# A change to a kernel

A Trainium2 kernel in raw Bass. Each change is traced through the code before it is run; then its result is given, and at the end why.

## The inputs

From the reference program:

~~~python
D_MODEL = 1024
BATCH = 1
SEQ = 512
DEPTH = 2
N_MIXERS = 3
HEAD_DIM = 64
DIFF_HEADS = D_MODEL // (2 * HEAD_DIM)
ATTN_QBLOCK = 128
DIL_HEADS = D_MODEL // HEAD_DIM
DIL_PATTERNS = ((128, 1), (512, 4), (2048, 16))
DIL_QBLOCK = 64
RWKV_HEADS = D_MODEL // HEAD_DIM
DECAY_LORA = 64
AAA_LORA = 64
GATE_LORA = 128
MEM_LEN = 256
XATT_HEADS = 4
D_FF = 2816
CONV_WIDTH = 3
ALPHA = (2 * DEPTH) ** 0.25
BETA = (8 * DEPTH) ** -0.25
LN_EPS = 1e-5
GN_EPS = 64e-5
NEG_INF = -1e30
N_A = len(range(0, DEPTH, N_MIXERS))
N_B = len(range(1, DEPTH, N_MIXERS))
N_C = len(range(2, DEPTH, N_MIXERS))
DEPTH_2 = 1
CHUNK = 64
GLA_HEADS = 4
GLA_DK = 64
GLA_DV = 128
GLA_GATE_RANK = 16
GLA_TAU = 16.0
ATT_HEADS = 8
ATT_DH = 64
IDX_HEADS = 8
IDX_DH = 32
TOPK_MAX = 256
Q_BLOCK = CHUNK
REL_BUCKETS = 32
REL_MAX_DIST = 128
N_GROUPS = 4
EXPERTS_PER_GROUP = 8
N_EXPERTS = N_GROUPS * EXPERTS_PER_GROUP
EXPERT_TOPK = 2
D_EXPERT = 128
EPS = 1e-6
GLA_QK_W = GLA_HEADS * GLA_DK
def setup_inputs(seed=0):
    out = dict(first_inputs(seed))
    for name, value in second_inputs(seed + 1).items():
        if name != "x":
            out[name + "_2"] = value
    return out
def setup_inputs(seed=0):
    import zlib
    import numpy as np
    out = dict(_drawn_inputs(seed))
    spreads = {}
    factors = {'diff_lambda': 5.7,
     'diff_subln': 3.174,
     'ffn_conv_b': 3.189,
     'g_gla_2': 10.674,
     'g_q_2': 8.0,
     'g_k_2': 8.0,
     'b_rg_2': 26.809,
     'b_re_2': 17.576,
     'rel_bias_2': 4.168,
     'g_ffn_2': 2.86}
    for name, (base, spread) in spreads.items():
        noise = np.random.default_rng([zlib.crc32(name.encode()), seed]).standard_normal(out[name].shape)
        drawn = base * np.exp(spread * noise) if base else spread * noise
        out[name] = jnp.asarray(drawn.astype(out[name].dtype))
    for name, factor in factors.items():
        out[name] = (out[name] * factor).astype(out[name].dtype)
    return out
~~~

## The kernel

This version passes the check below. Parts that the changes do not touch are left out, as marked.

~~~python
import math
from contextlib import ExitStack
import numpy as np
import concourse.bass as bass
from concourse import mybir
F32 = mybir.dt.float32
F32R = mybir.dt.float32r
I32 = mybir.dt.int32
ALU = mybir.AluOpType
ACT = mybir.ActivationFunctionType
AX_X = mybir.AxisListType.X
P = 128
T = 512
TT = T // P
# ... lines 15 to 19 left out
UC = 256
# ... lines 21 to 35 left out
DIFF_SLOPES = [2.0 ** -(h + 1) for h in range(DIFF_H)]
SLOPES = [2.0 ** (-8.0 * (h + 1) / DIL_H) for h in range(DIL_H)]
# ... lines 38 to 42 left out
class Lin:
    def __init__(self, base, step=0, reg=None):
        self.base, self.step, self.reg = base, step, reg
    def __add__(self, k):
        return Lin(self.base + k, self.step, self.reg)
    def __mul__(self, k):
        return Lin(self.base * k, self.step * k, self.reg)
    def half(self):
        assert self.step % 2 == 0
        return Lin(self.base // 2, self.step // 2, self.reg)
    @property
    def v(self):
        return self.base if self.reg is None or self.step == 0 else self.reg * self.step + self.base
    def at(self):
        return slice(self.base, self.base + 1) if self.reg is None or self.step == 0 else bass.ds(self.v, 1)
# ... lines 58 to 94 left out
def program(nc, a, out):
    with ExitStack() as ctx:
        base = (nc.sbuf_base + 31) // 32 * 32
        def at(name, kb, shape, dt=F32):
            return nc.alloc_sbuf_tensor_at(name, shape, dt, offset=base + int(kb * 1024))
# ... lines 100 to 102 left out
        xh = at("xh", 16, [P, KC, T], F32R)
        xl = at("xl", 32, [P, KC, T], F32R)
# ... lines 105 to 120 left out
        A0 = 146
# ... lines 122 to 146 left out
        x_v = at("x_v", A0 + 32, [P, 2, D])
        x_q = at("x_q", 114, [P, KC, T])
        next_v = at("next_v", 110, [P, 2, 2, UC])
        x_pt = at("x_pt", A0 + 40, [P, 8, T])
        x_e = [at(f"x_e{n}", kb, [P, 4 * M]) for n, kb in enumerate((A0, A0 + 4, 106, 110))]
        f_c = at("f_c", A0, [P, 2, T])
        f_g = at("f_g", A0 + 4, [P, 2, T])
        f_y = at("f_y", A0 + 24, [P, 2, T])
        i_q = at("i_q", A0, [P, 2, T])
        i_k = at("i_k", A0 + 4, [P, T])
        i_mask_of = at("i_mask_of", A0 + 9, [P, TT * (TT + 1) // 2 * P])
        s_k = at("s_k", A0 + 14, [P, TT, T])
        s_q = at("s_q", A0 + 22, [P, TT, T])
        q_n4 = at("q_n4", A0 + 38, [P, 2, TT, T])
        s_v = at("s_v", A0 + 30, [P, TT, T])
        g_q = at("g_q", A0 + 38, [P, 2, T])
        g_k = at("g_k", A0 + 42, [P, TT, UC])
        g_v = at("g_v", A0 + 46, [P, TT, T])
        g_r = at("g_r", A0 + 30, [P, TT, T])
        g_a = at("g_a", 138, [P, TT, UC])
        g_d = at("g_d", 200, [P, TT, UC])
        g_dec = at("g_dec", 204, [P, 2, 8])
        walpha = at("walpha", 205, [P, UC])
        sm_t = at("sm_t", A0 + 14, [P, T])
        e_z = at("e_z", A0, [P, KC, T])
        e_tok = at("e_tok", A0 + 16, [P, TT, D])
        rt_t = at("rt_t", 110, [36, T])
        route = at("route", 112, [P, ROUTE])
        m_lg = at("m_lg", A0 + 48, [P, TT, 36])
        m_rb = at("m_rb", A0 + 48.75, [P, 36])
        m_tmp = at("m_tmp", A0 + 49, [P, TT, GROUPS, PER_GROUP])
        m_e = at("m_e", A0 + 49.5, [P, 5, TT, PER_GROUP])
        m_g = at("m_g", A0 + 50.25, [P, 16, TT])
        m_oh = at("m_oh", A0 + 50.5, [P, 3, TT, GROUPS])
        p_w = at("p_w", A0 + 50.75, [P, 192])
        p_row = at("p_row", A0 + 51.5, [P, TT], I32)
        p_group = at("p_group", A0 + 51.75, [P, 3], I32)
# ... lines 184 to 213 left out
        i_r = at("i_r", 142, [P, 2, T])
        ps = ctx.enter_context(nc.psum_tensor("ps", [P, 8, T], F32))
# ... lines 216 to 243 left out
        U_QI, U_SM, U_QA, U_KA, U_VA, U_RA, U_QB, U_KB, U_VB, U_GA, U_GB, U_BR, U_OUT, U_RT = (
# ... lines 245 to 249 left out
        drained = [sem("drained0"), sem("drained1")]
# ... lines 251 to 270 left out
        sm_done, wi_tr, wi_s, i_qk, i_relu, i_acc, i_cut, i_mask, i_edge = (
            sem(n) for n in ("sm_done", "wi_tr", "wi_s", "i_qk", "i_relu", "i_acc", "i_cut",
# ... lines 273 to 286 left out
        e_hi, e_lo, e_done, e_xtr, e_xhi, e_xlo, e_silu, e_prod, e_htr, e_hhi, e_hlo = (
            sem("e_" + n) for n in ("hi", "lo", "done", "xtr", "xhi", "xlo", "silu", "prod", "htr", "hhi", "hlo"))
# ... lines 289 to 295 left out
        def dil_units(pg, j):
# ... lines 297 to 301 left out
            group = pg // 2 + 1
            if pg % 2 == 0:
                return [(Lin(U_ATT[1] + first), None, 0, group)]
            return [(Lin(U_ATT[1] + first + k), None, k + 1, group) for k in range(2)]
# ... lines 306 to 365 left out
        def emptied(eng, u):
            eng.wait_ge(drained[slot_of(u)], (u.half() * 2 + 2).v)
# ... lines 368 to 383 left out
        def _(sp):
# ... lines 385 to 454 left out
            def dil_load(u, pg, p, group):
                if group is None:
                    pair(u, lqkv, 3 * p * D + pg * P, (3 * p + 1) * D + pg * P)
                else:
                    square(u, lqkv, (3 * p + 2) * D + group * UC)
            for n, unit in enumerate(dil_first()):
                dil_load(*unit)
# ... lines 462 to 470 left out
            for pg, j in DIL_STEPS:
                for unit in dil_units(pg, j):
                    dil_load(*unit)
# ... lines 474 to 479 left out
            square(Lin(U_QA), w_in, C_QA)
# ... lines 481 to 484 left out
            square(Lin(U_KA), w_in, C_KA)
# ... lines 486 to 494 left out
            for n, (u, col) in enumerate(((U_QB, C_QB), (U_KB, C_KB), (U_VB, C_VB))):
# ... lines 496 to 525 left out
            def expert_weights(v, group):
                kind, g, half = EXPERT_UNITS[v]
                m, first = v % RAWS, group * PER_GROUP + g % PAIRS * 2
# ... lines 529 to 640 left out
        def _(act):
            def high(u, n=UC):
                s = slot_of(u)
                if u.step == 0 and u.base >= UNITS:
                    return
                act.wait_ge(raw_in[s], (u.half() * 32 + 32).v)
                if u.base >= 2:
                    act.wait_ge(chunk_done, (u * 2 + -2).v)
                act.activation(wh[:, s, 0:4, 0:n], raw[:, s, 0:4, 0:n], ACT.Copy).then_inc(hi_done, 1)
                act.activation(wh[:, s, 4:8, 0:n], raw[:, s, 4:8, 0:n], ACT.Copy).then_inc(hi_done, 1)
            def bank(j):
                return ps[:, j]
            def done(u, j):
                act.wait_ge(chunk_done, (u * 2 + (j + 1)).v)
            def copy_half(u, j, dst, func=ACT.Copy, scale=1.0):
                done(u, j)
                act.activation(dst(j), bank(j), func, scale=scale).then_inc(drained[slot_of(u)], 1)
            def copy_out(u, dst, func=ACT.Copy, scale=1.0):
                copy_half(u, 0, dst, func, scale)
                high(u + 2)
                copy_half(u, 1, dst, func, scale)
# ... lines 662 to 664 left out
            for c in range(KC):
                act.wait_ge(rows_landed[c // 2], 16)
                act.activation(xh[:, c], X[:, c], ACT.Copy).then_inc(xh_ready, 1)
                if c == 1:
                    high(Lin(0))
            high(Lin(1))
# ... lines 671 to 673 left out
            act.activation(subln8, par[:, 0, R_SUBLN:R_SUBLN + 1], ACT.Copy, scale=1 - LAMBDA_INIT)
# ... lines 675 to 680 left out
            def diff_store(u, role, j):
                g = u.base // 3
                copy_half(u, j, lambda j: (d_q, d_k)[role][:, g % 2, j],
                          scale=1.0 if role else 1 / DIFF_SLOPES[2 * g + j])
            def diff_exp(n):
# ... lines 686 to 689 left out
                for c in range(2):
                    act.activation((d_e, d_e1)[c][:, n % 3], d_t[:, b, c], ACT.Exp, bias=negm[:, b, c:c + 1],
                                   scale=0.125 * DIFF_SLOPES[h], accum_out=sums[:, b, c:c + 1]).then_inc(d_exp, 1)
# ... lines 693 to 699 left out
            def diff_head(h, stage):
# ... lines 701 to 708 left out
                elif stage == 1:
# ... lines 710 to 712 left out
                    act.activation(ps[:, 3], mean[:], ACT.Exp, scale=-0.5).then_inc(d_ln, 1)
                else:
                    act.wait_ge(d_on, h + 1)
                    act.activation(ps[:, 3], t2[:, 0], ACT.Copy, scale=subln8).then_inc(d_z, 1)
                    act.wait_ge(d_z, h + 1)
                    act.activation(ah[:, h], ps[:, 3], ACT.Copy).then_inc(ah_ready, 1)
            def diff_step(n):
                if n < DIFF_ITEMS:
                    diff_exp(n)
                    for u, role, q in diff_units(n):
                        if q == 1 and role < 2:
                            diff_store(u, role, 0)
                        if q == 3:
                            done(u, 1)
                            high(u + 2)
# ... lines 728 to 735 left out
            for u in range(3):
                if u < 2:
                    diff_store(Lin(u), u, 0)
                done(Lin(u), 1)
                high(Lin(u + 2))
# ... lines 741 to 747 left out
            def dil_project(u, pg, p, group):
                if group is None:
                    copy_half(u, 0, lambda j: l_q[:, pg % 2, p], scale=inv_slope[:, pg:pg + 1])
                    done(u, 1)
                    high(u + 2)
                    copy_half(u, 1, lambda j: l_k[:, pg % 2, p])
                else:
                    done(u, 1)
                    high(u + 2)
            def dil_exp(n, hd):
                m = n % 2
                act.wait_ge(l_negm, 2 * n + hd + 1)
                act.activation(l_e(n, hd), l_e(n, hd), ACT.Exp, bias=negm[:, hd, m:m + 1],
                               scale=0.125 * SLOPES[2 * (n // TT) + hd], accum_out=sums[:, hd, m:m + 1]
# ... lines 762 to 770 left out
            def dil_step(n, units):
# ... lines 772 to 785 left out
                for k, (u, pg, p, group) in enumerate(units):
                    if k == 0 and group is None:
                        copy_half(u, 0, lambda j: l_q[:, pg % 2, p], scale=inv_slope[:, pg:pg + 1])
                    if k == 0 and n >= 2:
                        dil_copy(n - 2, 2)
                    done(u, 1)
                    high(u + 2)
                    if group is None:
                        copy_half(u, 1, lambda j: l_k[:, pg % 2, p])
                if not units:
                    dil_copy(n - 2, 2)
            def next_values_high(half):
                def after(k):
                    u = Lin(U_NEXT_MV[2 * half + k])
                    done(u, 1)
                    high(u + 2)
                return after
            def norm(n, g_row, b_row=None, keep=False, memory=None, values=None):
# ... lines 804 to 818 left out
                act.activation(ps[:, RSTD], rstd[:], ACT.Exp, scale=-0.5).then_inc(ln_act, 1)
                for c in range(KC):
# ... lines 821 to 828 left out
                    if b_row is None:
                        act.activation(z, t2[:, c % 2], ACT.Copy, scale=par[:, 0, g_row + c:g_row + c + 1]
                                       ).then_inc(z_ready, 1)
                    else:
                        act.activation(by_class, as_u_j(t2[:, c % 2]), ACT.Identity,
                                       scale=par[:, 0, g_row + c:g_row + c + 1],
# ... lines 835 to 840 left out
                    else:
                        act.activation(xh[:, c], z, ACT.Copy).then_inc(xh_ready, 1)
# ... lines 843 to 847 left out
            def square_one(u, k, n, j):
                c = k * 2 + j
                act.wait_ge(drained[slot_of(u)], (u.half() * 2 + (j + 1)).v)
                act.wait_ge(acc_q_done, (c + KC * min(n, 6)).v)
                act.activation(t2[:, j:j + 1], X[:, c.at(), :], ACT.Square).then_inc(sq_done, 1)
            def residual(u0, n, early=None):
                def body(u, k):
                    square_one(u, k, n, 0)
                    done(u, 1)
                    high(u + 2)
# ... lines 858 to 863 left out
                done(Lin(u0 + 3), 1)
                high(Lin(u0 + 5))
            def skip(u, k):
                done(u, 1)
                high(u + 2)
# ... lines 869 to 873 left out
            def after_attention(layer):
                n0 = n = 3 * layer
                u0 = U_WO[layer]
                for k in range(2):
                    square_one(Lin(u0 + k), Lin(k), n, 0)
                    done(Lin(u0 + k), 1)
                    high(Lin(u0 + k + 2))
# ... lines 881 to 883 left out
                done(Lin(u0 + 2), 1)
                high(Lin(u0 + 4))
                square_one(Lin(u0 + 2), Lin(2), n, 1)
                squares(Lin(u0 + 3), Lin(3), n)
                done(Lin(u0 + 3), 1)
                high(Lin(u0 + 5))
                u0 = U_MEM[layer]
                def memory_unit(k):
                    u = Lin(u0 + k)
                    done(u, 0)
                    act.activation(x_k[:, 2 * k], bank(0)[:, 0:M], ACT.Copy).then_inc(drained[slot_of(u)], 1)
                    done(u, 1)
                    high(u + 2)
                    act.activation(x_k[:, 2 * k + 1], bank(1)[:, 0:M], ACT.Copy).then_inc(drained[slot_of(u)], 1)
                norm(n, R_LNG + 8 * n, R_LNB + 8 * n, memory=memory_unit)
                def queries(u, k):
                    for j in range(2):
                        done(u, j)
                        if j == 1:
                            high(u + 2)
                        act.activation(x_q[:, (k * 2 + j).at(), :], ps[:, j:j + 1],
                                       ACT.Copy).then_inc(drained[slot_of(u)], 1)
                over(act, U_MQ[layer], 4, queries)
                def cross_exp(i):
                    act.wait_ge(x_negm, TT * layer + i + 1)
                    for h in range(4):
                        at_ = 2048 + 1024 * (i % 2) + h * M
                        act.activation(x_e[i][:, h * M:(h + 1) * M], flat[:, at_:at_ + M], ACT.Exp,
                                       bias=negm[:, i % 2, h:h + 1], scale=1 / 16,
# ... lines 913 to 918 left out
                def values_out(k):
                    if layer == 0:
                        done(Lin(U_MV + k), 1)
                        high(Lin(U_MV + k + 2))
# ... lines 923 to 938 left out
                for part, width in enumerate(HIDDEN_PARTS):
                    def hidden(u, k):
# ... lines 941 to 943 left out
                        done(u, 0)
                        act.activation(f_c[:, b], bank(0), ACT.Identity, scale=w1, bias=bias).then_inc(f_cd, 1)
                        act.wait_ge(drained[s], (u.half() * 2 + 1).v)
                        act.activation(f_g[:, b], f_c[:, b], ACT.Gelu).then_inc(f_gd, 1)
                        done(u, 1)
                        high(u + 2)
                        act.wait_ge(drained[s], (u.half() * 2 + 2).v)
# ... lines 951 to 963 left out
            for unit in dil_first():
                dil_project(*unit)
            for n, (pg, j) in enumerate(DIL_STEPS):
                dil_step(n, dil_units(pg, j))
            for n in range(len(DIL_STEPS) - 2, len(DIL_STEPS)):
                for turn in range(3):
                    dil_copy(n, turn)
            dil_high(KC - 1)
            after_attention(1)
            norm(6, R_GMIX)
            def unit(u, dst, func=ACT.Copy, scale=1.0):
                copy_out(Lin(u), dst, func, scale)
            def pairs_of(x):
                return lambda j: x[:, 2 * j:2 * j + 2, :].rearrange("p t n -> p (t n)")
            unit(U_QI, lambda j: i_q[:, j])
            s = U_SM % 2
            done(Lin(U_SM), 0)
            act.activation(sm_t[0:80, :], ps[0:80, 0, :], ACT.Copy).then_inc(sm_done, 1)
            done(Lin(U_SM), 1)
            high(Lin(U_SM + 2))
            act.activation(i_k[:], ps[:, 1], ACT.Copy).then_inc(drained[s], 1)
            act.sem_inc(drained[s], 1)
# ... lines 986 to 1000 stand in the diff
                    done(u, j)
                    if j == 1:
                        high(u + 2)
                    act.activation(g_v[:, 2 * j:2 * j + 2, k * UC:(k + 1) * UC],
                                   bank(j).rearrange("p (t n) -> p t n", t=2), ACT.Copy
                                   ).then_inc(drained[slot_of(u)], 1)
            for k in range(2):
                unit(U_RA + k, lambda j: g_r[:, 2 * k + j], ACT.Silu)
            exp_and_ln()
            for j in range(2):
                act.wait_ge(g_mm, j + 1)
                act.activation(pairs_of(g_d)(j), ps[:, 4 + j], ACT.Abs).then_inc(g_abs, 1)
            for j in range(2):
                act.wait_ge(g_abs, 1 + j)
                act.activation(pairs_of(g_d)(j), pairs_of(g_d)(j), ACT.Exp, scale=-1.0).then_inc(g_abs, 1)
            for j in range(2):
# ... lines 1017 to 1030 stand in the diff
                    act.wait_ge(g_ll, h - 1)
                act.activation(zz[:, h % 2], ps[:, 4 + h], ACT.Copy).then_inc(g_sq, 1)
                act.activation(t2[:, h % 2], ps[:, 4 + h], ACT.Square).then_inc(g_sq, 1)
            def gla_rstd(h):
                act.wait_ge(g_st_mm, h + 1)
                if h >= 1:
                    act.wait_ge(g_ln, 2 * h)
                act.activation(mean[:], ps[:, 4 + h], ACT.Ln, bias=eps_rms).then_inc(g_ln, 1)
                act.wait_ge(g_ln, 2 * h + 1)
                if h >= 1:
                    act.wait_ge(g_n, h)
                act.activation(rstd[:], mean[:], ACT.Exp, scale=-0.5).then_inc(g_ln, 1)
            def gla_high(h):
                act.wait_ge(g_y, h + 1)
                act.activation(gh[:, h], zz[:, h % 2], ACT.Copy).then_inc(g_hh, 1)
            gla_squares(0)
            gla_squares(1)
            act.wait_ge(g_o, TT)
# ... lines 1049 to 1057 stand in the diff
            def shared_values(k, j):
                u = Lin(U_VB + k)
                done(u, j)
# ... lines 1061 to 1077 stand in the diff
                shared_values(1, j)
            act.wait_ge(q_mm, 8)
            for n in (1, 0):
                act.activation(q_n4[:, n], ps[:, 4 - 4 * n:8 - 4 * n], ACT.Ln, bias=eps_rms).then_inc(q_ln, 1)
            for n in range(2):
                act.wait_ge(q_ln, 2 - n)
                act.activation(q_n4[:, n], q_n4[:, n], ACT.Exp, scale=-0.5).then_inc(q_ln, 1)
            def shared_exp(n, hd):
                w, m = P * (n % TT + 1), n % 2
                act.wait_ge(s_negm, 2 * n + hd + 1)
                act.activation(s_e(n, hd)[:, 0:w], s_e(n, hd)[:, 0:w], ACT.Exp, bias=negm[:, hd, m:m + 1], scale=0.125,
                               accum_out=sums[:, hd, m:m + 1]).then_inc(s_exp, 1)
            def shared_copy(n, hd):
                w = P * (n % TT + 1)
                act.wait_ge(s_tr, 2 * n + hd + 1)
# ... lines 1093 to 1095 left out
            def gate_raw(u, k, j):
                done(u, j)
                if j == 1:
                    high(u + 2)
# ... lines 1100 to 1102 left out
                act.activation(dst, bank(j), ACT.Copy).then_inc(drained[slot_of(u)], 1)
            def gate(u, k, halves=range(2)):
                for j in halves:
                    done(u, j)
                    if j == 1:
                        high(u + 2, P if u.base + 2 >= U_BR else UC)
                    act.activation(gate_b[:, 2 * k + j], bank(j), ACT.Sigmoid).then_inc(drained[slot_of(u)], 1)
# ... lines 1110 to 1125 left out
            def gate_late(k):
                for j in range(2):
                    act.wait_ge(drained[(U_GA + k) % 2], (U_GA + k) // 2 * 2 + j + 1)
# ... lines 1129 to 1135 left out
            def branch(u, k, n=P):
                done(u, 1)
                high(u + 2, n)
                act.wait_ge(b_sum, (k + 1).v)
                act.activation(xh[:, k.at(), :], zz[:, k.base % 2:k.base % 2 + 1, :], ACT.Copy).then_inc(xh_ready, 1)
# ... lines 1141 to 1153 left out
            done(Lin(U_RT), 0)
# ... lines 1155 to 1200 left out
        def _(dve):
            def bank(j):
                return ps[:, j]
            def done(u, j):
                dve.wait_ge(chunk_done, (u * 2 + (j + 1)).v)
# ... lines 1206 to 1210 left out
            for c in range(KC):
                dve.wait_ge(xh_ready, c + 1)
                dve.tensor_tensor(xl[:, c], X[:, c], xh[:, c].bitcast(F32), ALU.subtract).then_inc(xl_ready, 1)
# ... lines 1214 to 1224 left out
            def diff_values(u, j):
                done(u, j)
                dve.tensor_copy(d_v[:, u.base // 3 % 2, 2 * j:2 * j + 2, :], bank(j).rearrange("p (t n) -> p t n", t=2)
                                ).then_inc(drained[slot_of(u)], 1)
# ... lines 1229 to 1275 left out
            def dil_values(u, p, group):
                for j in range(2):
                    done(u, j)
                    dve.tensor_copy(l_v[:, group % 2, p, 2 * j:2 * j + 2, :], bank(j).rearrange("p (t n) -> p t n", t=2)
                                    ).then_inc(drained[slot_of(u)], 1)
# ... lines 1281 to 1304 left out
            def dil_step(n, units):
# ... lines 1306 to 1312 left out
                for u, pg, p, group in units:
                    if group is not None:
                        dil_values(u, p, group)
# ... lines 1316 to 1319 left out
            def scale_input(c, r):
                x_hi, x_lo, out = xh[:, c.at(), :].bitcast(F32), xl[:, c.at(), :].bitcast(F32), X[:, c.at(), :]
# ... lines 1322 to 1327 left out
            def update(u, k, r=None, n=None):
# ... lines 1329 to 1332 left out
                for j in range(2):
# ... lines 1334 to 1337 left out
                    done(u, j)
                    if r == 3:
                        dve.tensor_tensor(by_class(xc), by_class(xc), classes(psum), ALU.add).then_inc(drained[s], 1)
                    else:
                        dve.tensor_tensor(xc, xc, psum, ALU.add).then_inc(drained[s], 1)
                    if n is not None and c.base < KC - 1:
                        last = c.base == KC - 2
                        if n < 6:
                            own(drained[s], u.half() * 2 + (j + 1))
# ... lines 1347 to 1356 left out
            def next_values_copy(half):
                def after(k):
# ... lines 1359 to 1361 left out
                    for j in range(2):
                        done(u, j)
                        dve.tensor_copy(next_v[:, j, k, :], bank(j)[:, 0:UC]).then_inc(drained[slot_of(u)], 1)
                return after
            def norm(n, rms=False, keep=False, values=None):
# ... lines 1367 to 1379 left out
                for c in range(KC + 1):
# ... lines 1381 to 1391 left out
                    if e >= 0 and not keep:
                        dve.wait_ge(xh_ready, KC * event + e + 1)
                        dve.tensor_tensor(xl[:, e], e_z[:, e] if n == 7 else ps[:, 2 + e % 2], xh[:, e].bitcast(F32),
                                          ALU.subtract).then_inc(xl_ready, 1)
            def after_attention(layer):
# ... lines 1397 to 1409 left out
                def cross_values(k):
# ... lines 1411 to 1413 left out
                    for j in range(2):
                        done(u, j)
                        dve.tensor_copy(x_v[:, j, k * UC:(k + 1) * UC], bank(j)[:, 0:UC]
                                        ).then_inc(drained[slot_of(u)], 1)
# ... lines 1418 to 1455 left out
                for part, width in enumerate(HIDDEN_PARTS):
                    def hidden(u, k):
# ... lines 1458 to 1462 left out
                        dve.scalar_tensor_tensor(out=f_c[:, b, 1:T], in0=bank(0)[:, 0:T - 1], scalar=w0,
                                                 in1=f_c[:, b, 1:T], op0=ALU.mult, op1=ALU.add).then_inc(f_left, 1)
                        own(f_left, F + 1)
                        dve.scalar_tensor_tensor(out=f_c[:, b, 0:T - 1], in0=bank(0)[:, 1:T], scalar=w2,
                                                 in1=f_c[:, b, 0:T - 1], op0=ALU.mult, op1=ALU.add
                                                 ).then_inc(drained[s], 1)
                        done(u, 1)
                        dve.wait_ge(f_gd, (F + 1).v)
                        dve.tensor_tensor(f_y[:, b], f_g[:, b], bank(1), ALU.mult).then_inc(drained[s], 1)
# ... lines 1472 to 1482 left out
            for u, pg, p, group in dil_first():
                if group is not None:
                    dil_values(u, p, group)
# ... lines 1486 to 1497 left out
            for m in range(8 * (TT - 1)):
                i, h = m // 8 + 1, m % 8
                w = P * (i + 1)
                dve.wait_ge(i_relu, m + 1)
                if h == 0:
                    dve.tensor_scalar(i_m(i, 0, w), i_r[:, m % 2, 0:w], wi_row[:, i, h:h + 1], None, ALU.mult
                                      ).then_inc(i_acc, 1)
                else:
                    own(i_acc, m)
                    dve.scalar_tensor_tensor(out=i_m(i, 0, w), in0=i_r[:, m % 2, 0:w], scalar=wi_row[:, i, h:h + 1],
                                             in1=i_m(i, 0, w), op0=ALU.mult, op1=ALU.add).then_inc(i_acc, 1)
                if h == 7:
                    own(i_acc, m + 1)
# ... lines 1511 to 1531 left out
            for j in range(2):
                dve.wait_ge(g_ex, j + 1)
                half = slice(2 * j, 2 * j + 2)
                dve.tensor_tensor(g_d[:, half, :], g_d[:, half, :], g_k[:, half, :], ALU.mult).then_inc(g_kd, 1)
# ... lines 1536 to 1547 left out
            def gla_scale(h):
# ... lines 1549 to 1552 left out
                dve.scalar_tensor_tensor(out=z, in0=z, scalar=par[:, 0, R_GGLA:R_GGLA + 1], in1=g_r[:, h],
# ... lines 1554 to 1562 left out
            for n in range(8):
                if n % 4 == 0:
                    dve.wait_ge(q_ln, 3 + n // 4)
                x, row = ((s_q, R_GQ), (s_k, R_GK))[n // 4]
# ... lines 1567 to 1596 left out
            def branch(u, k):
# ... lines 1598 to 1600 left out
                for j in range(2):
                    done(u, j)
                    dve.tensor_tensor(t2[:, j:j + 1], (gate_a, gate_b)[j][:, k.at(), :],
                                      ps[:, j:j + 1], ALU.mult).then_inc(drained[s], 1)
                own(drained[s], u.half() * 2 + 2)
                dve.tensor_tensor(zz[:, b], t2[:, 0], t2[:, 1], ALU.add).then_inc(b_sum, 1)
                dve.wait_ge(xh_ready, (k + (KC * MIXED + 1)).v)
                dve.tensor_tensor(xl[:, k.at(), :], zz[:, b:b + 1], xh[:, k.at(), :].bitcast(F32), ALU.subtract
# ... lines 1609 to 1621 left out
            done(Lin(U_RT), 1)
            dve.tensor_tensor(m_lg[:], bank(1)[:, 0:TT * 36].rearrange("p (t n) -> p t n", t=TT),
                              m_rb[:].unsqueeze(1).to_broadcast([P, TT, 36]), ALU.add).then_inc(drained[U_RT % 2], 1)
            own(drained[U_RT % 2], U_RT + 1)
            dve.sem_inc(drained[U_RT % 2], 1)
# ... lines 1627 to 1733 left out
            def sorted_low(tile, half):
                dve.wait_ge(e_xhi, 2 * tile + half + 1)
                c = slice(4 * half, 4 * half + 4)
# ... lines 1737 to 1751 left out
            def hidden_low(g):
                two = slice(g % PAIRS * 2, g % PAIRS * 2 + 2)
# ... lines 1754 to 1783 left out
        def _(pe):
            def begin(u):
                pe.wait_ge(lo_done, (u + 1).v)
                return slot_of(u)
            def free(u, j):
                if u.base >= 1:
                    before = u + -1
                    pe.wait_ge(drained[slot_of(before)], (before.half() * 2 + (j + 1)).v)
# ... lines 1792 to 1797 left out
            def columns(u, hi, lo, kcs=KC, width=T, ready=None, count=2):
                s = begin(u)
                def product(j, kc):
                    cols = slice(j * P, (j + 1) * P)
                    if kc == 0:
                        free(u, j)
                    mm = triple(ps[:, j, 0:width], wh[:, s, kc, cols], wl[:, s, kc, cols],
                                hi[:, kc], lo[:, kc], kc == 0, kc == kcs - 1)
                    if kc == kcs - 1:
                        mm.then_inc(chunk_done, 1)
                if ready:
                    for kc in range(kcs):
                        ready(kc)
                        for j in range(count):
                            product(j, kc)
                else:
                    for j in range(count):
                        for kc in range(kcs):
                            product(j, kc)
            def rows(u, hi, lo, tiles=TT, bank=0):
                s = begin(u)
                for t in range(tiles):
                    rows_of(u, s, t, hi, lo, TT // tiles, bank)
            def rows_of(u, s, t, hi, lo, halves=1, bank=0):
                j, side = (t // 2, t % 2) if halves == 1 else (t, 0)
                last = side == 2 - halves
                if side == 0 and bank == 0:
                    free(u, j)
                for kc in range(KC):
                    mm = triple(ps[:, bank + j, side * UC:(side + 1) * UC],
                                hi[:, kc, t * P:(t + 1) * P], lo[:, kc, t * P:(t + 1) * P], wh[:, s, kc], wl[:, s, kc],
                                kc == 0, kc == KC - 1)
                if last:
                    mm.then_inc(chunk_done, 1)
            def quarter(u, group, q):
                s = slot_of(u)
                if q == 0:
                    begin(u)
                if group is not None:
                    rows_of(u, s, q, xh, xl)
                    return
                j = q // 2
                cols = slice(j * P, (j + 1) * P)
                if q % 2 == 0:
                    free(u, j)
                for kc in range(4 * (q % 2), 4 * (q % 2) + 4):
                    mm = triple(ps[:, j], wh[:, s, kc, cols], wl[:, s, kc, cols], xh[:, kc], xl[:, kc],
                                kc == 0, kc == KC - 1)
                if q % 2:
                    mm.then_inc(chunk_done, 1)
            def split_ready(event):
                return lambda kc: pe.wait_ge(xl_ready, KC * event + kc + 1)
            def diff_scores(n):
# ... lines 1851 to 1856 left out
                for c in range(2):
                    half = slice(64 * c, 64 * c + 64)
# ... lines 1859 to 1883 left out
            def diff_step(n):
                if n < DIFF_ITEMS:
                    diff_scores(n)
                    for u, role, q in diff_units(n):
                        quarter(u, 0 if role == 2 else None, q)
# ... lines 1889 to 1893 left out
            def differential(ready):
                columns(Lin(0), xh, xl, ready=ready)
                columns(Lin(1), xh, xl)
                rows(Lin(2), xh, xl)
# ... lines 1898 to 1904 left out
            def dil_scores(n):
                j, par_ = n % TT, n // TT % 2
                cols = slice(j * P, (j + 1) * P)
                if n >= 1:
                    pe.wait_ge(l_scored, 4 * n)
                for hd in range(2):
                    part = slice(64 * hd, 64 * hd + 64)
                    pe.matmul(ps[:, 4 + hd], l_q[part, par_, 0, cols], l_k[part, par_, 0, :], start=True, stop=True)
                for p in (1, 2):
                    for hd in range(2):
                        part = slice(64 * hd, 64 * hd + 64)
# ... lines 1916 to 1933 left out
            def dil_mix(n):
                pg, j = n // TT, n % TT
                group = pg // 2 % 2
# ... lines 1937 to 1939 left out
                for k in range(6):
                    for hd in range(2):
                        cols = slice(64 * (2 * (pg % 2) + hd), 64 * (2 * (pg % 2) + hd) + 64)
                        value = l_v[:, group, 0, k, cols] if k < TT else l_v[:, group, k - 3, j, cols]
# ... lines 1944 to 1948 left out
            def dil_step(n, units):
                dil_scores(n)
                for q in range(TT):
                    if units:
                        u, _, _, group = units[0]
                        quarter(u, group, q)
                    if n >= 2 and q < 3:
                        dil_flip(n - 2, q)
                for u, _, _, group in units[1:]:
                    for q in range(TT):
                        quarter(u, group, q)
                if n >= 2:
                    dil_mix(n - 2)
            def dilated(ready):
                for unit, (u, _, _, group) in enumerate(dil_first()):
                    if group is None:
                        columns(u, xh, xl, ready=ready if unit == 0 else None)
                    else:
                        rows(u, xh, xl)
# ... lines 1968 to 1975 left out
            def stats(n):
# ... lines 1977 to 1981 left out
                pe.wait_ge(drained[last % 2], last // 2 * 2 + 2)
# ... lines 1983 to 1985 left out
            def next_value_rows(half):
                for k in range(2):
                    rows(Lin(U_NEXT_MV[2 * half + k]), mh, ml, tiles=2)
            def after_attention(layer):
# ... lines 1990 to 1992 left out
                columns(Lin(u0), ah, al, ready=lambda kc: pe.wait_ge(got, kc + 1))
                columns(Lin(u0 + 1), ah, al)
                columns(Lin(u0 + 2), ah, al)
                columns(Lin(u0 + 3), ah, al)
                pe.wait_ge(ml_done, 4 * (layer + 1))
                stats(n0)
                for k in range(4):
                    columns(Lin(U_MEM[layer] + k), mh, ml, width=M)
                first = split_ready(n0 + 1)
                over(pe, U_MQ[layer], 4, lambda u, k: columns(u, xh, xl, ready=first if k.base == 0 else None))
# ... lines 2003 to 2018 left out
                def values(k):
                    if layer == 0:
                        rows(Lin(U_MV + k), mh, ml, tiles=2)
# ... lines 2022 to 2049 left out
                over(pe, U_MO[layer], 4, lambda u, k: columns(
# ... lines 2051 to 2055 left out
                for part, width in enumerate(HIDDEN_PARTS):
                    first = split_ready(n0 + 2) if part == 0 else None
                    over(pe, u0, width, lambda u, k: columns(u, xh, xl, ready=first if k.base == 0 else None))
                    over(pe, u0 + width, 4, lambda u, k: columns(
# ... lines 2060 to 2069 left out
            def square_stats():
                pe.wait_ge(acc_q_done, KC * 6 + KC)
                pe.matmul(ps[:, SQUARE], mean_d, acc_q[:], start=True, stop=False)
                pe.wait_ge(sq_done, KC * 7 + KC)
                pe.matmul(ps[:, SQUARE], mean_d, t2[:, 1], start=False, stop=True).then_inc(stat_mm, 1)
            for c in range(KC):
                pe.wait_ge(sq_done, KC * 6 + c + 1)
                pe.matmul(ps[:, 5], mean_d, zz[:, c % 2], start=c == 0, stop=c == KC - 1
                          ).then_inc(keep_mm, 1)
            columns(Lin(U_QI), xh, xl, ready=split_ready(6))
            columns(Lin(U_SM), xh, xl, count=1)
            pe.wait_ge(sm_done, 1)
            free(Lin(U_SM), 1)
            pe.matmul(ps[:, 1], rep32[0:32, :], sm_t[0:32, :], start=True, stop=True
                      ).then_inc(chunk_done, 1)
# ... lines 2085 to 2100 stand in the diff
                columns(Lin(U_RA + k), xh, xl)
            pe.wait_ge(i_relu, 8 * (TT - 1))
            pe.wait_ge(wa_in, 48)
            for t in range(TT):
                mm = pe.matmul(ps[:, 4 + t // 2, (t % 2) * UC:(t % 2 + 1) * UC], sm_t[64:81, t * P:(t + 1) * P],
                               walpha[64:81, :], start=True, stop=True)
# ... lines 2107 to 2112 stand in the diff
                               start=True, stop=True)
                if t % 2:
                    mm.then_inc(g_mm, 1)
            for b in range(2):
                for p in range(2):
                    for ch in range(TT):
                        part = slice(64 * b, 64 * b + 64)
# ... lines 2120 to 2126 stand in the diff
                for h in (2 * p, 2 * p + 1):
                    for c in range(8):
                        part = slice(64 * (c % 2), 64 * (c % 2) + 64)
                        mm = pe.matmul(ps[64 * (h % 2):64 * (h % 2) + 64, 4 + 2 * p + c % 2, c // 2 * P:(c // 2 + 1) * P],
# ... lines 2131 to 2137 stand in the diff
                for c in range(8):
                    mm = pe.matmul(ps[:, 4 + h, 64 * c:64 * (c + 1)], g_st[part, h // 2, c, :],
                                   g_q[part, h // 2, 64 * c:64 * (c + 1)], start=True, stop=True)
                mm.then_inc(g_o, 1)
# ... lines 2142 to 2154 stand in the diff
                if n == 4:
                    emptied(pe, Lin(U_VB))
                    emptied(pe, Lin(U_VB + 1))
                pe.matmul(ps[:, (n + 4) % 8], half_mean, q_n4[:, n // 4, n % 4], start=True, stop=True
                          ).then_inc(q_mm, 1)
            def shared_scores(n):
                p, i = n // TT, n % TT
                if i == 0:
                    pe.wait_ge(q_n, 5 + p)
                if n >= 1:
                    pe.wait_ge(s_scored, 2 * n)
                for hd in range(2):
                    part = slice(64 * hd, 64 * hd + 64)
                    pe.matmul(ps[:, 4 + hd, 0:P * (i + 1)], s_q[part, p, i * P:(i + 1) * P], s_k[part, p, 0:P * (i + 1)],
                              start=True, stop=True).then_inc(s_qk, 1)
# ... lines 2170 to 2189 left out
            columns(Lin(U_GA), xh, xl)
            for n in range(SHARED_STEPS + 2):
# ... lines 2192 to 2196 left out
                if n < SHARED_STEPS:
                    quarter(Lin(U_GA + 1 + n // 4), None, n % 4)
                else:
                    for q in range(2):
                        quarter(Lin(U_GB + 1), None, 2 * (n - SHARED_STEPS) + q)
                if n >= 2:
                    shared_mix(n - 2)
            for k in range(2, 4):
                columns(Lin(U_GB + k), xh, xl)
            pe.wait_ge(s_ll, TT)
            pe.wait_ge(g_ll, TT)
            def branch(u, k):
                s = begin(u)
# ... lines 2210 to 2218 left out
            over(pe, U_OUT, 4, lambda u, k: columns(u, xh, xl, ready=first if k.base == 0 else None))
            square_stats()
            columns(Lin(U_RT), xh, xl, ready=split_ready(8), count=1)
# ... lines 2222 to 2281 left out
            def down(v, g):
# ... lines 2283 to 2287 left out
                for part in range(2):
                    for e in range(2):
                        cols = slice(e * D + part * T, e * D + (part + 1) * T)
# ... lines 2291 to 2327 left out
def by_chunk(rows):
    return np.ascontiguousarray(rows.reshape(rows.shape[0], KC, P).transpose(2, 1, 0))
def parameters(inputs):
    par = np.zeros((P, 3, P), np.float32)
    for row, name in ((R_LNG, "ln_g"), (R_LNB, "ln_b"), (R_GMIX, "g_mix_2"), (R_GFFN, "g_ffn_2"),
                      (R_SUBLN, "diff_subln"), (R_GGLA, "g_gla_2")):
        rows = inputs[name].reshape(-1, P)
        par[:, 0, row:row + rows.shape[0]] = rows.T
# ... lines 2336 to 2358 left out
~~~

## The check

Each version is built for the chip and then run in the instruction-level simulator with its race detector on. The run must end, and the outputs must be finite and agree with the reference within bounds. A version can fail by a data race, a semaphore race, a deadlock, NaN or inf, wrong values, a read of memory that it has not written, or a refusal by the build. The simulator fills memory that was never written with NaN and refuses most reads of bytes that still belong to an earlier tile.

## Change 1, to the kernel above

~~~diff
--- before.py
+++ after.py
@@ -986,15 +986,26 @@
             act.wait_ge(wi_tr, 1)
             act.activation(wi_row, ps[:, 4, 0:32].rearrange("p (t n) -> p t n", t=TT), ACT.Copy, scale=1 / 16
                            ).then_inc(wi_s, 1)
-            for m in range(8 * (TT - 1)):
-                i = m // 8 + 1
-                act.wait_ge(i_qk, m + 1)
-                if m >= 2:
-                    act.wait_ge(i_acc, m - 1)
-                act.activation(i_r[:, m % 2, 0:P * (i + 1)], ps[:, 4 + m % 4, 0:P * (i + 1)], ACT.Relu
-                               ).then_inc(i_relu, 1)
-            unit(U_QA, lambda j: g_q[:, j], scale=1 / 8)
-            unit(U_KA, pairs_of(g_k))
+            def index_relus(group):
+                for m in range(4 * group, 4 * group + 4):
+                    i = m // 8 + 1
+                    act.wait_ge(i_qk, m + 1)
+                    if m >= 2:
+                        act.wait_ge(i_acc, m - 1)
+                    act.activation(i_r[:, m % 2, 0:P * (i + 1)], ps[:, 4 + m % 4, 0:P * (i + 1)], ACT.Relu
+                                   ).then_inc(i_relu, 1)
+            index_relus(0)
+            index_relus(1)
+            copy_half(Lin(U_QA), 0, lambda j: g_q[:, j], scale=1 / 8)
+            index_relus(2)
+            high(Lin(U_QA + 2))
+            copy_half(Lin(U_QA), 1, lambda j: g_q[:, j], scale=1 / 8)
+            index_relus(3)
+            index_relus(4)
+            copy_half(Lin(U_KA), 0, pairs_of(g_k))
+            index_relus(5)
+            high(Lin(U_KA + 2))
+            copy_half(Lin(U_KA), 1, pairs_of(g_k))
             for k in range(2):
                 u = Lin(U_VA + k)
                 for j in range(2):
@@ -1017,14 +1028,15 @@
                 act.wait_ge(g_abs, 3 + j)
                 act.activation(pairs_of(g_d)(j), pairs_of(g_d)(j), ACT.Ln, bias=ones[:, 0:1]).then_inc(g_abs, 1)
             unit(U_QB, lambda j: s_q[:, j])
+            unit(U_QB + 1, lambda j: s_q[:, 2 + j])
             for j in range(2):
                 act.wait_ge(g_mm, j + 3)
                 act.activation(pairs_of(g_d)(j), ps[:, 6 + j], ACT.Exp).then_inc(g_ex, 1)
             act.wait_ge(g_mm, 5)
             for j in range(2):
                 act.activation(g_dec[:, j], ps[:, 4 + j, 0:8], ACT.Exp, scale=1 / 16).then_inc(g_ex, 1)
-            unit(U_QB + 1, lambda j: s_q[:, 2 + j])
             unit(U_KB, lambda j: s_k[:, j])
+            unit(U_KB + 1, lambda j: s_k[:, 2 + j])
             def gla_squares(h):
                 act.wait_ge(g_o, h + 1)
                 if h >= 2:
@@ -1049,9 +1061,6 @@
             for s in range(2):
                 act.wait_ge(drained[s], (U_QB + s) // 2 * 2 + 2)
             act.activation(q_n4[:, 0], s_q[:], ACT.Square).then_inc(q_sq, 1)
-            unit(U_KB + 1, lambda j: s_k[:, 2 + j])
-            gla_rstd(0)
-            gla_rstd(1)
             for s in range(2):
                 act.wait_ge(drained[s], (U_KB + s) // 2 * 2 + 2)
             act.activation(q_n4[:, 1], s_k[:], ACT.Square).then_inc(q_sq, 1)
@@ -1061,17 +1070,19 @@
                 act.activation(s_v[:, 2 * j:2 * j + 2, k * UC:(k + 1) * UC],
                                bank(2 * k + j).rearrange("p (t n) -> p t n", t=2), ACT.Copy
                                ).then_inc(drained[slot_of(u)], 1)
+            gla_rstd(0)
+            gla_rstd(1)
+            done(Lin(U_VB), 1)
+            high(Lin(U_VB + 2))
             for h in range(2):
                 gla_high(h)
                 gla_squares(h + 2)
-            done(Lin(U_VB), 1)
-            high(Lin(U_VB + 2))
+            for j in range(2):
+                shared_values(0, j)
             gla_rstd(2)
             gla_rstd(3)
             gla_high(2)
             gla_high(3)
-            for j in range(2):
-                shared_values(0, j)
             done(Lin(U_VB + 1), 1)
             high(Lin(U_VB + 3))
             for j in range(2):
@@ -2085,16 +2096,24 @@
             for t in range(TT):
                 tr = pe.transpose(ps[:, 4, t * 8:(t + 1) * 8], sm_t[32:40, t * P:(t + 1) * P], ident[32:40, 32:40])
             tr.then_inc(wi_tr, 1)
+            def index_scores(group):
+                for m in range(4 * group, 4 * group + 4):
+                    i, h = m // 8 + 1, m % 8
+                    rows_ = slice(32 * (h % 4), 32 * (h % 4) + 32)
+                    if m >= 4:
+                        pe.wait_ge(i_relu, m - 3)
+                    pe.matmul(ps[:, 4 + m % 4, 0:P * (i + 1)], i_q[rows_, h // 4, i * P:(i + 1) * P],
+                              i_k[rows_, 0:P * (i + 1)], start=True, stop=True).then_inc(i_qk, 1)
+            quarter(Lin(U_QA), None, 0)
             pe.wait_ge(wi_s, 1)
-            for m in range(8 * (TT - 1)):
-                i, h = m // 8 + 1, m % 8
-                rows_ = slice(32 * (h % 4), 32 * (h % 4) + 32)
-                if m >= 4:
-                    pe.wait_ge(i_relu, m - 3)
-                pe.matmul(ps[:, 4 + m % 4, 0:P * (i + 1)], i_q[rows_, h // 4, i * P:(i + 1) * P],
-                          i_k[rows_, 0:P * (i + 1)], start=True, stop=True).then_inc(i_qk, 1)
-            columns(Lin(U_QA), xh, xl)
-            rows(Lin(U_KA), xh, xl)
+            index_scores(0)
+            for q in range(1, TT):
+                quarter(Lin(U_QA), None, q)
+                index_scores(q)
+            for q in range(TT):
+                quarter(Lin(U_KA), 0, q)
+                if q < 2:
+                    index_scores(4 + q)
             for k in range(2):
                 rows(Lin(U_VA + k), xh, xl)
             for k in range(2):
@@ -2107,6 +2126,7 @@
                 if t % 2:
                     mm.then_inc(g_mm, 1)
             columns(Lin(U_QB), xh, xl)
+            columns(Lin(U_QB + 1), xh, xl)
             for t in range(TT):
                 pe.wait_ge(g_la, t // 2 + 1)
                 mm = pe.matmul(ps[:, 6 + t // 2, (t % 2) * UC:(t % 2 + 1) * UC], later, g_a[:, t, :],
@@ -2120,7 +2140,7 @@
                         mm = pe.matmul(ps[:, 4 + b, p * 4 + ch:p * 4 + ch + 1], g_a[part, ch, p * P:(p + 1) * P],
                                        ones[part, 0:1], start=True, stop=True)
             mm.then_inc(g_mm, 1)
-            columns(Lin(U_QB + 1), xh, xl)
+            columns(Lin(U_KB), xh, xl)
             pe.wait_ge(g_kd, 2)
             pe.wait_ge(g_ex, 4)
             for p in range(2):
@@ -2131,7 +2151,7 @@
                                        g_d[part, c // 2, 64 * h:64 * h + 64], g_v[part, c // 2, P * h:P * (h + 1)],
                                        start=True, stop=True)
                 mm.then_inc(g_mm, 1)
-            columns(Lin(U_KB), xh, xl)
+            columns(Lin(U_KB + 1), xh, xl)
             pe.wait_ge(g_state, 16)
             for h in range(TT):
                 part = slice(64 * (h % 2), 64 * (h % 2) + 64)
@@ -2142,13 +2162,15 @@
             def gla_stats(h):
                 pe.wait_ge(g_sq, 2 * h + 2)
                 pe.matmul(ps[:, 4 + h], mean_p, t2[:, h % 2], start=True, stop=True).then_inc(g_st_mm, 1)
-            columns(Lin(U_KB + 1), xh, xl)
+            rows(Lin(U_VB), xh, xl)
             gla_stats(0)
             gla_stats(1)
-            rows(Lin(U_VB), xh, xl)
-            gla_stats(2)
-            gla_stats(3)
-            rows(Lin(U_VB + 1), xh, xl, bank=2)
+            s = begin(Lin(U_VB + 1))
+            for t in range(TT):
+                if t == 3:
+                    gla_stats(2)
+                    gla_stats(3)
+                rows_of(Lin(U_VB + 1), s, t, xh, xl, bank=2)
             pe.wait_ge(q_sq, 2)
             pe.wait_ge(g_ln, 2 * TT)
             for n in range(8):
~~~

### Trace

1. Hunks, in order.
- ACT 986: 24 index ReLUs split into six groups of four, mixed with the U_QA and U_KA copies (`i_r`, banks 4–7 and 0–1, `i_relu`, `drained`, g_q, g_k).
- ACT 1017: unit U_QB+1 goes before the `g_ex` exponentials, and U_KB+1 directly behind U_KB (s_q, s_k).
- ACT 1049: the U_KB+1 copy and `gla_rstd(0/1)` leave their place.
- ACT 1061: `gla_rstd(0/1)` and `high(U_VB+2)` are re-placed; `shared_values(0, j)` moves ahead of `gla_rstd(2)` (s_v, banks 0–1).
- PE 2096: scores in six groups between quarters of U_QA and U_KA.
- PE 2107–2142: U_QB+1, U_KB and U_KB+1 each move one place earlier.
- PE 2142: rows of U_VB go before `gla_stats(0/1)`; stats 2 and 3 go inside U_VB+1 at t = 3 (banks 4–7, and banks 2–3 for the rows).

2. Can the index section deadlock? PE issues quarter 0 of QA, then waits `wi_s` 1. ACT reaches that increment without needing QA. Scores m = 0..3 have no relu wait. ReLU m waits `i_qk` m+1. PE then runs quarter 1, which posts QA's first chunk, and scores 4..7, which wait `i_relu` 1..4. ACT's groups 0 and 1 need exactly m = 0..7, then `copy_half(QA, 0)` needs the chunk already posted.

3. Middle trip: quarter 2 calls `free(QA, 1)`, waiting for SM's second drain, which ACT posts before the ReLUs. Scores 8..11 wait `i_relu` 5..8, all in group 1. ACT group 2 takes them, then `high(QA+2)` waits `chunk_done` for QA's second half. PE posts that at quarter 3, before scores 12..15, whose waits are 9..12, group 2. No cycle.

4. Last trips: KA quarter 0 needs QA's drain 1, given before group 2. Scores 16..19 wait 13..16, group 3, which ACT issues after `copy_half(QA, 1)`. KA quarter 1 posts its first chunk through `rows_of` with `t = 1`. Scores 20..23 wait 17..20, group 4. ACT issues group 4 before `copy_half(KA, 0)`. Group 5 follows and KA quarters 2 and 3 need only QA drain 2. The chain closes.

5. Is bank 0 free for quarter 0 before `wi_s`? `free(QA, 0)` waits `drained` of SM, incremented by the i_k copy and the `sem_inc`, both behind the sm_t copy on ACT. ACT is strict FIFO by the Trainium skill (TensorE page), so bank 0's reader has finished. The transposes use bank 4, and scores(0) still comes after `wi_s`. Fine.

6. Do the earlier copies hit live bytes? A0 = 146. g_q is at 184–188 KiB and g_k at 188–192; i_q 146–150, i_k 150–152, i_r 142–146 and i_mask_of 155–160 are clear of them. s_q is 168–176. s_k is 160–168 and sm_t is 160–162; sm_t's last printed reads are the walpha matmuls, issued before U_KB on PE, and the U_KB copy waits for a later PE chunk. The second half, s_k[:, 2:4], is 164–168. The placement of g_st, gh and zz is left out, so nothing is concluded about them.

7. Moved projections and prefetch: `unit(u)` issues `high(u+2)`. U_QB+1 on PE needs the lo of its weights and U_QB's drains; ACT's `unit(U_QB)` follows the `g_abs` chain, which needs only g_mm 1 and 2, posted earlier. ACT's `unit(U_QB+1)` waits for its columns, which PE issues before the `later` matmuls that raise g_mm 3 and 4. PE U_KB precedes `g_kd`/`g_ex` waits; its `free` needs U_QB+1 drains, issued before the exponentials. PE U_KB+1 precedes `g_state`; its `free` needs U_KB's drains, which ACT posts after g_mm 5, and PE has raised that by then. No cycle.

8. Tail order for stats: PE runs rows of U_VB (freed by U_KB+1 drains), stats 0 and 1 (g_sq 2 and 4, from `gla_squares(0)` and `(1)`), then t = 0..2 of U_VB+1 into banks 2–3, then stats 2 and 3, waiting g_sq 6 and 8. ACT reaches `gla_squares(3)` after `gla_high(1)` and before any wait on U_VB+1. `gla_rstd(2)` waits `g_st_mm` 3, posted after `gla_squares(2)`. This also moves forward.

9. Does `shared_values(0, j)` write bytes still wanted? Its body is `done(u, j)` and `act.activation(s_v[:, 2 * j:2 * j + 2, k * UC:(k + 1) * UC], ...)`. With `s_v = at("s_v", A0 + 30, [P, TT, T])` and `g_r = at("g_r", A0 + 30, [P, TT, T])`, s_v and g_r are the same 8 KiB, 176–184. For k = 0, j = 0 it replaces columns 0..255 of g_r[:, 0] and g_r[:, 1]; for j = 1, columns 0..255 of g_r[:, 2] and g_r[:, 3].

10. Who reads g_r? DVE's `gla_scale(h)`: `scalar_tensor_tensor(out=z, in0=z, scalar=par[...R_GGLA...], in1=g_r[:, h], ...)`. Heads 0 and 1 are past: `gla_high(h)` waits `g_y` h+1, and both calls stand before the write. That leaves heads 2 and 3. Before the change, `gla_high(3)` waited `g_y` 4 ahead of the write. Now ACT issues `gla_squares(3)`, `shared_values(0, 0)`, `shared_values(0, 1)`, then `gla_rstd(2)`, `gla_rstd(3)`, `gla_high(2)`. No wait on `g_y` 3 or 4 stands before the write.

11. Ordered the wrong way, or merely unordered? The gate for head 2 acts on z, which is normalised with the rstd of head 2. That rstd is produced by `gla_rstd(2)`, behind both writes on ACT, and `g_ln` is raised on its completion. ACT is FIFO, so a DVE that waits for `g_ln` 6 reads g_r[:, 2] after the overwrite on every schedule. The lines with gla_scale's own waits (1549–1552) are left out. If scaling did not wait for rstd, the read and write would be unordered instead; the names g_n, then gate, then g_y point to the first reading.

12. Effect on a chip: for heads 2 and 3 the SiLU gate of tokens 0..255 becomes the shared-attention value projection, finite numbers unrelated to the gate. They go through `gla_high` into gh and the output branch. The later s_v contents themselves stay right. The magnitude is of order one against the gate, and g_gla_2 is scaled by 10.674, so the error is not small.

13. Weighing: the index interleaving and the stats moves close. The overwrite of g_r[:, 2:4] before heads 2 and 3 are gated is met on every schedule. Wrong values are forecast first, with a race report as the lesser possibility, should gla_scale be free of the rstd wait.

Verdict before the run: it gives wrong values (chance of passing: 4 in 100).

### Result

The version failed with a semaphore race.

~~~text
SemaphoreRace: PE (I-19748) waits for semaphore $106 drained1 >= 157, which can be met by Activation (I-4442) (incremented it to 157) and also by Activation (I-4443) (incremented it to 158): on hardware the wait may pass after either.
~~~

## Trying a fix

The two increments of `drained1` most likely belong to `U_SM`: the `i_k` copy raises it to 157, and the adjacent `act.sem_inc(drained[s], 1)` raises it to 158. No wait stands between them, and a sequencer increment need not follow the copy's completion. PE's wait for 157 is `free(Lin(U_QA), 0)`. The hunk at PE 2096 put `quarter(Lin(U_QA), None, 0)` ahead of `wi_s` and every `i_relu` wait, which formerly stood before it. The `sem_inc` can be made to follow the copy's increment; a wait on `drained[s]` supplies that and keeps the early quarter. Printed DVE code for `U_RT` already does so with `own`. The second fault, in steps 9 to 12, is mended too: `shared_values(0, j)` returns behind `gla_high(3)`, since `s_v` overlays `g_r`.

~~~diff
--- before.py
+++ after.py
@@ -983,4 +983,5 @@
             high(Lin(U_SM + 2))
             act.activation(i_k[:], ps[:, 1], ACT.Copy).then_inc(drained[s], 1)
+            act.wait_ge(drained[s], U_SM // 2 * 2 + 1)
             act.sem_inc(drained[s], 1)
             act.wait_ge(wi_tr, 1)
@@ -1078,10 +1079,10 @@
                 gla_high(h)
                 gla_squares(h + 2)
-            for j in range(2):
-                shared_values(0, j)
             gla_rstd(2)
             gla_rstd(3)
             gla_high(2)
             gla_high(3)
+            for j in range(2):
+                shared_values(0, j)
             done(Lin(U_VB + 1), 1)
             high(Lin(U_VB + 3))
~~~

The increment to 158 now follows the one to 157, so PE's wait is safe whether or not 158 has come. The count stays the same. Writing `s_v` after `g_y` 4 keeps the gates of heads 2 and 3, and PE's statistics do not need those drains. The remaining risks are the left-out DVE order of the low halves, which could deadlock against the earlier projections, and the left-out placement of `g_st` beside the earlier `s_k` write. Chance of passing: 66 in 100.

The patched version passed the check.

The run confirms the patch as a whole, not on a chip. The wait cures the semaphore race. Neither edit was tested alone, so the `s_v` fault is not proven by a run. One phrase is false: not "every `i_relu` wait" stood before quarter 0, as `pe.wait_ge(i_relu, 8 * (TT - 1))` follows `U_RA`. That `own` is a wait was a guess. The early `shared_values(0, j)` is given up; `wi_s` before quarter 0 would also mend the race, since it restores the old order, but quarter 0 could then no longer be issued before `wi_s` is raised; that was not run.

## Why change 1 failed

An increment that a `>=` wait did not count can race only when it is ordered neither after the wait nor after the increments that the wait counted. The `sem_inc` was ordered after neither. It is a sequencer operation, and the Trainium skill (PSUM page) says such an increment can fire while the earlier engine instruction is in flight.

Before the change `pe.wait_ge(wi_s, 1)` protected the wait: `wi_s` is raised by a later ACT instruction, behind the `sem_inc`.

An early pass looks harmless on a chip. Quarter 0 writes only bank 0, whose reader PE has already awaited through `sm_done`. Bank 1 needs both increments.

The second fault's rule is that a buffer may be overwritten only after its last reader. `g_y` 4, awaited in `gla_high(3)`, gave that order, provided that the left-out end of `gla_scale` raises it; no run shows what its absence does.

The trace in hindsight. Step 5 reached the place and closed it wrongly. It noted that `drained` is raised by "the i_k copy and the `sem_inc`", then asked only whether bank 0 was free. It leaned on ACT's FIFO, though that covers engine instructions. It never compared the awaited count with the two increments, nor asked what the moved `pe.wait_ge(wi_s, 1)` had covered. The lines for both were printed; the value of U_SM was not, and the comparison holds for any value.

Steps 9 to 12 name a second fault, and the overlap of s_v and g_r is in the printed code. Its outcome is not run, and step 11's order through rstd rested on unprinted waits of `gla_scale`. The patched version does not have it: `shared_values(0, j)` stands behind `gla_high(3)` again.

Step 13 ranked that fault first, although the index section runs earlier. Its statement that the index interleaving closes is false as well: steps 2 to 4 argue only that it does not deadlock, and the semaphore race lies in it.

To carry over. When work moves ahead of a wait, recompute each wait it contains and list the increments that the passed wait used to cover. An engine increment followed by a `sem_inc` on one semaphore, with nothing that orders the two, leaves the intermediate value ambiguous for a wait that may run before both are in.
